# A change to a kernel

A Trainium2 kernel in raw Bass. Each change is traced through the code before it is run; then its result is given, and at the end why.

## The inputs

From the reference program:

~~~python
D_MODEL = 1024
BATCH = 1
SEQ = 256
DEPTH = 2
N_META = 16
CHUNK = 128
PAD = CHUNK - N_META
EPS = 1e-6
NEG_INF = -1e30
D_FF = 2816
FOX_HEADS = 8
FOX_DIM = 64
FOX_W = FOX_HEADS * FOX_DIM
GDN_HEADS = 4
GDN_DK = 128
GDN_DV = 128
GDN_CONV = 4
GDN_QKW = GDN_HEADS * GDN_DK
GDN_VW = GDN_HEADS * GDN_DV
GDN_QKV = 2 * GDN_QKW + GDN_VW
HYB_SIZES = (FOX_W, FOX_W, FOX_W, FOX_HEADS, GDN_QKV, GDN_HEADS, GDN_HEADS, GDN_VW)
HYB_IN = 3 * FOX_W + FOX_HEADS + GDN_QKV + 2 * GDN_HEADS + GDN_VW
MIX_W = FOX_W + GDN_VW
RWKV_HEAD = 64
RWKV_HEADS = D_MODEL // RWKV_HEAD
RWKV_DECAY_LORA = 64
RWKV_A_LORA = 64
RWKV_GATE_LORA = 160
RWKV_GN_EPS = 64e-5
_first_inputs = first_inputs
_narrow_inputs = first_inputs
ATTN_HEADS = 8
HEAD_DIM = 64
ATTN_W = ATTN_HEADS * 2 * HEAD_DIM
Q_BLOCK = 128
LRU_W = D_MODEL
LRU_BLOCKS = 8
LRU_BW = LRU_W // LRU_BLOCKS
LRU_C = 8.0
CONV_W = 4
N_BRANCH = 2
IN_COLS = 3 * ATTN_W + 2 * LRU_W + N_BRANCH * D_MODEL
PEER_HEADS = 8
N_KEYS = 128
def setup_inputs(seed=0):
    out = dict(first_inputs(seed))
    for name, value in second_inputs(seed + 1).items():
        if name != "x":
            out[name + "_2"] = value
    return out
def setup_inputs(seed=0):
    import zlib
    import numpy as np
    out = dict(_drawn_inputs(seed))
    spreads = {}
    factors = {'lambda_qk_2': 3.553,
     'subln_g_2': 29.877,
     'conv_b_2': 6.587,
     'gate_a_b_2': 23.674,
     'gate_x_b_2': 22.879}
    for name, (base, spread) in spreads.items():
        noise = np.random.default_rng([zlib.crc32(name.encode()), seed]).standard_normal(out[name].shape)
        drawn = base * np.exp(spread * noise) if base else spread * noise
        out[name] = __import__('jax').numpy.asarray(drawn.astype(out[name].dtype))
    for name, factor in factors.items():
        out[name] = (out[name] * factor).astype(out[name].dtype)
    return out
~~~

## The kernel

This version passes the check below. Parts that the changes do not touch are left out, as marked.

~~~python
import itertools
import math
from collections import namedtuple
from contextlib import ExitStack, contextmanager
import numpy as np
import concourse.bass as bass
from concourse import mybir
F32 = mybir.dt.float32
U32 = mybir.dt.uint32
ALU = mybir.AluOpType
ACT = mybir.ActivationFunctionType
AX = mybir.AxisListType.X
P = 128
D = 1024
KD = D // P
# ... lines 16 to 29 left out
TP = NC * C
# ... lines 31 to 33 left out
REGION = 5632
SLOT = REGION // 2
def named(**items):
    return namedtuple("Named", items)(**items)
def columns(spec):
    at, out = 0, {}
    for name, n in spec:
        out[name] = (at, n)
        at += n
    return out, at
VEC, NV = columns([
# ... lines 45 to 49 left out
CONST, NCONST = columns([
# ... lines 51 to 56 left out
def constant(cst, name, rows=slice(None), first=0, n=None):
    kept, early = cst
    at, wide = CONST[name]
    at, wide = at + first, wide if n is None else n
    return kept[rows, at:at + wide] if at < NKEPT else early[rows, at - NKEPT:at - NKEPT + wide]
def constants():
    c = np.zeros((P, NCONST), np.float32)
    def put(name, rows, value):
        at, n = CONST[name]
        c[rows, at:at + n] = value
# ... lines 67 to 72 left out
    put("levels", slice(None), np.concatenate(level, 1))
# ... lines 74 to 86 left out
    for name, first, heads, wide, value in (("sel", ROW_F, FOX_H, P, -8.0), ("sel_g64", ROW_A, GDN_H, C, 1.0),
                                            ("sel", ROW_A, GDN_H, P, 1.0), ("sel", ROW_B, GDN_H, P, 1.0),
                                            ("spread_one", 0, KD, P, 1.0), ("spread_two", 0, 2 * KD, P // 2, 1.0)):
        at, n = CONST[name]
        for h in range(heads):
            c[first + h, at + h * wide:at + (h + 1) * wide] = value
# ... lines 93 to 121 left out
class Weights:
    def __init__(self, nc, ctx):
        self.ring = ctx.enter_context(nc.sbuf_tensor("weight_ring", [P, 2 * REGION], F32))
        self.landed = [[ctx.enter_context(nc.semaphore(f"weights_landed_{r}{s}")) for s in range(2)] for r in range(2)]
    def slot(self, region, s, wide):
        at = region * REGION + s * SLOT
        return self.ring[:, at:at + wide]
    def first(self, eng, region, tile, wide):
        for s in range(2):
            eng.dma_start(self.slot(region, s, wide), tile(s)).then_inc(self.landed[region][s], 16)
    def rest(self, eng, region, tile, wide, count, tile_ready, per):
        with eng.Fori(1, count // 2) as i:
            for s in range(2):
                eng.wait_ge(tile_ready, (2 * i + s - 1) * per)
                eng.dma_start(self.slot(region, s, wide), tile(2 * i + s)).then_inc(self.landed[region][s], 16)
def vec(ctx_vec, name, first=0, n=None):
    at, wide = VEC[name]
    return ctx_vec[:, at + first:at + first + (wide if n is None else n)]
# ... lines 140 to 156 left out
def head_sums(pe, cst, src, tiles, heads_per_tile, out, done):
    rows = KD * heads_per_tile
    for m in range(tiles):
        pick = constant(cst, ("pick_one", "pick_two")[heads_per_tile - 1], first=rows - heads_per_tile * (m + 1), n=rows)
        mm = pe.matmul(out[0:rows, :], pick, src[:, m, :], start=(m == 0), stop=(m == tiles - 1))
    mm.then_inc(done, 1)
def spread_head(pe, cst, rows, m, heads_per_tile, out):
    n = KD * heads_per_tile
    spread = constant(cst, ("spread_one", "spread_two")[heads_per_tile - 1], slice(0, n), m * P, P)
    return pe.matmul(out, spread, rows[0:n, :], start=True, stop=True)
NORM = ("squares", "square_sum", "root", "normed")
def gemm_pe(pe, S, w, region, count, halves, rhs, banks, ktiles=KD, normed=None):
    with pe.Fori(0, count // 2) as i:
        for s in range(2):
            pe.wait_ge(w.landed[region][s], 16 * (i + 1))
# ... lines 172 to 180 left out
def first_block(nc, a, w, x, xn, cst, vcs, psum, psum_all):
    def const(name, rows=slice(None), first=0, n=None):
        return constant(cst, name, rows, first, n)
# ... lines 184 to 195 left out
    def load_rest(sp, g, count, tile_ready, per):
        w.rest(sp, g % 2, *plan[g], count, tile_ready, per)
        if g + 1 < len(plan):
            w.first(sp, (g + 1) % 2, *plan[g + 1])
    def ffn(g, n):
        with nc.sbuf_tensor(f"hidden_{n}", [P, KF, T], F32) as hid, \
# ... lines 202 to 204 left out
            with phase(nc, *NORM, "tile_ready", "bank_free", "gate_ready", shared=w.landed[g % 2]) as (block, S):
# ... lines 206 to 213 left out
                def _(act):
                    norm_act(act, S, x[:, :, :], sq[:, :, :], rs[:, :], banks[7], D)
# ... lines 216 to 221 left out
                def _(dve):
                    step = Steps(dve, S.dve_step)
                    dve.sem_inc(S.bank_free, 4)
# ... lines 225 to 231 left out
            with phase(nc, "tile_ready", "bank_free", shared=w.landed[(g + 1) % 2]) as (block, S):
# ... lines 233 to 241 left out
    def add_back(dve, S, count, scale, banks, halves):
        n = 2 * halves
        dve.sem_inc(S.bank_free, n)
# ... lines 245 to 251 left out
    def hold(pe, S, *waits):
        for sem, value in waits:
            pe.wait_ge(sem, value)
        pe.sem_inc(S.held, 1)
# ... lines 256 to 259 left out
    def solve_pe(pe, S, c, groups, b, banks_of):
        def products(s, out, left, right, done):
            first = stream_columns(groups, s).start
            for g in range(groups // STREAMS):
                for q in (slice(0, C), slice(C, P)):
                    mm = pe.matmul(out[q, g * C:(g + 1) * C], left(q, slice(first + g * C, first + (g + 1) * C)),
                                   right(q, slice(first + g * C, first + (g + 1) * C)), start=True, stop=True)
# ... lines 267 to 313 left out
    SOLVE = ("held", "xt_ready", "x_ready", "y_ready", "y_product", "xt_product", "x_product")
# ... lines 315 to 319 left out
    def hybrid(g):
# ... lines 321 to 323 left out
        with ExitStack() as cx:
# ... lines 325 to 327 left out
            rows = sb("rows", [P, TP])
# ... lines 329 to 335 left out
            with ExitStack() as c1:
# ... lines 337 to 341 left out
                with phase(nc, *NORM, "tile_ready", "bank_free", "side_weights", "v_ready", "v_read", "rows_ready", "conv_ready", "silu_ready", "held",
                           shared=w.landed[g % 2]) as (block, S):
# ... lines 344 to 347 left out
                    def _(act):
                        act.dma_start(wv[:, :, :], a["hyb_v"]).then_inc(S.side_weights, 16)
                        act.dma_start(wrow[:, :, :], a["hyb_rows"]).then_inc(S.side_weights, 16)
                        norm_act(act, S, x[:, :, :], sq[:, :, :], rs[:, :], banks[7], D)
# ... lines 352 to 368 left out
                    def _(dve):
                        step = Steps(dve, S.dve_step)
                        dve.sem_inc(S.bank_free, 4)
                        norm_dve(dve, S, step, x, xn, rs[:, :], vec(vcs, "mix_norm", 0, KD))
                        dve.memset(z[:, :, 0:PADC], 0.0)
                        dve.memset(rows[:, :], 0.0)
# ... lines 375 to 383 left out
                        with step.loop(3, 4 * CONV) as i3:
                            for b in take(i3 + 2):
                                i = 4 * i3 + b
                                dve.wait_ge(S.bank_free, 4 + 4 * (i3 + 2) + b + 1)
                                dve.sem_inc(S.held, 1)
# ... lines 389 to 392 left out
                                dve.sem_inc(S.conv_ready, 1)
                        list(take(5))
                        dve.wait_ge(S.rows_ready, 1)
                        step(dve.tensor_scalar(rows[0:64, 0:T], psum[4][0:64, 0:T], vec(vcs, "row_bias")[0:64, :],
# ... lines 397 to 402 left out
            with ExitStack() as c2:
# ... lines 404 to 409 left out
                with ExitStack() as c3:
# ... lines 411 to 414 left out
                    with phase(nc, "soft_ready", "tail_ready", "squares_ready", "root", "inverse", "spread", "spread_read", "bcast", "head_sums",
                               "cum_ready", "exp_ready", "tail_exp") as (block, S):
                        @block.vector
                        def _(dve):
# ... lines 419 to 423 left out
                            step(dve.scalar_tensor_tensor(out=t1[:, :], in0=rows[0:64, :], scalar=0.0, in1=t1[:, :], op0=ALU.max, op1=ALU.add))
# ... lines 425 to 454 left out
                        def _(act):
                            step = Steps(act, S.act_step)
                            step(act.activation(t2[:, :], rows[0:64, :], ACT.Abs))
# ... lines 458 to 486 left out
                with ExitStack() as c4:
                    sb4 = lambda n, shape: c4.enter_context(nc.sbuf_tensor(n, shape, F32))
# ... lines 489 to 494 left out
                    at = sb4("attn_t", [P, 2 * C])
# ... lines 496 to 504 left out
                    with phase(nc, *SOLVE, "chunk_in", "scores", "decays", "d_exp", "turned", "turned_in", "r_product", "r_ready",
                               "u_product", "u_ready", "o_product", "o_read", "s_product", "dve_held") as (block, S):
                        @block.vector
                        def _(dve):
# ... lines 509 to 511 left out
                            def take_in(c):
                                for dst, src in copies:
                                    dve.tensor_copy(dst[:, :, :], src[:, :, bass.ts(c, C)])
                                dve.tensor_copy(rc[:, 0, :], cum[:, bass.ts(c, C)])
                                dve.tensor_scalar(rc[:, 1, :], cum[:, bass.ts(c, C)], -1.0, None, ALU.mult).then_inc(S.chunk_in, 1)
                            def take_in_late(c):
                                dve.tensor_copy(qdc[:, :, :], qd[:, :, bass.ts(c, C)])
                                dve.tensor_copy(last_decay[:, :], eg[:, :, bass.ts(c, C)][:, :, C - 1:C].rearrange("p h o -> p (h o)"))
                            def chunk(c, more):
# ... lines 521 to 526 left out
                                step(dve.tensor_tensor(at[:, :], psum[0][:, 128:256], dmat[:, :], ALU.mult))
# ... lines 528 to 541 left out
                                dve.sem_inc(S.dve_held, 1)
# ... lines 543 to 545 left out
                                for odd, bank in ((0, 6), (1, 1)):
                                    last = dve.tensor_copy(ogp[:, :, odd, bass.ts(c, C)], psum[bank][:, 0:2 * C].rearrange("p (g i) -> p g i", g=2))
                                step(last)
                                dve.sem_inc(S.o_read, 1)
                            dve.sem_inc(S.o_read, 1)
# ... lines 551 to 564 left out
                        def _(pe):
                            with pe.Fori(0, NC) as c:
# ... lines 567 to 591 left out
                                for h, g_, q in heads:
                                    o = psum[(6, 1)[h % 2]][:, g_ * C:(g_ + 1) * C]
                                    pe.matmul(o, state[:, h, :], qdc[:, h, :], start=True, stop=False)
                                    mm = pe.matmul(o, U[q, g_, :], at[q, g_ * C:(g_ + 1) * C], start=False, stop=True)
# ... lines 596 to 721 left out
            with phase(nc, "tile_ready", "bank_free", shared=w.landed[(g + 1) % 2]) as (block, S):
# ... lines 723 to 731 left out
    def rwkv(g):
        banks = [b[:, 0:T] for b in psum]
        MU_R, MU_W, MU_K, MU_V, MU_A, MU_G = range(6)
        with ExitStack() as cx:
# ... lines 736 to 741 left out
            with ExitStack() as c0:
# ... lines 743 to 751 left out
                with phase(nc, *NORM) as (block, S):
                    @block.scalar
                    def _(act):
                        norm_act(act, S, x[:, :, :], mix[1][:, :, :], mix[0][:, 0, :], banks[7], D)
# ... lines 756 to 768 left out
                with ExitStack() as c1:
# ... lines 770 to 772 left out
                    w2a2 = sb("w2a2", [64, 2, D], c1)
                    g2 = sb("g2", [P, D], c1)
                    g2b = bonus[0:32, 4:8, :].rearrange("p m t -> p (m t)")[:, 0:D]
                    loads = ((w1[:, :, :], "rwkv_w1"), (a1[:, :, :], "rwkv_a1"), (g1[:, :, :], "rwkv_g1"), (w2a2[:, :, :], "rwkv_w2a2"),
                             (g2[:, :], "rwkv_g2a"), (g2b, "rwkv_g2b"))
                    for n, (dst, which) in enumerate(((r, MU_K), (k, MU_V), (v, MU_W))):
                        src, nxt = mix[n % 2], mix[(n + 1) % 2]
                        with phase(nc, "tile_ready", "bank_free", "lora_loads", shared=w.landed[(g + n) % 2]) as (block, S):
# ... lines 781 to 794 left out
                            def _(dve):
                                dve.sem_inc(S.bank_free, 4)
# ... lines 797 to 851 left out
                with ExitStack() as c2:
                    tmp = sb("rw_tmp", [P, KD, TP], c2)
                    with phase(nc, "kk_squares", "kk_sums", "kk_root", "kk_inverse", "kk_spread", "rk_ready", "rk_sums", "rk_read", "log_ready", "grown", "shifted", "exps") as (block, S):
                        @block.vector
                        def _(dve):
# ... lines 857 to 888 left out
                            dve.sem_inc(S.grown, 1)
# ... lines 890 to 920 left out
            with ExitStack() as c3:
                yt = v
                with ExitStack() as c4:
# ... lines 924 to 935 left out
                    with phase(nc, *SOLVE, "dve_held", "chunk_in", "scores", "scores_read", "turned", "turned_in", "rhs_product", "rhs_ready", "u_product",
                               "u_ready", "y_out", "y_read", "s_product", "scaled_ready") as (block, S):
                        @block.vector
                        def _(dve):
# ... lines 940 to 943 left out
                            def copy_doubled(at):
                                for name, src in (("b", a_), ("k", k), ("v", v)):
                                    for d in range(2):
                                        dve.tensor_copy(dup[name][:, :, d, :], src[:, :, at])
                            def copy_paired(at):
                                dve.tensor_copy(arc[:, :, 0:C], kk[:, :, at])
                                dve.tensor_copy(arc[:, :, C:2 * C], r[:, :, at]).then_inc(S.chunk_in, 1)
                            def chunk(c, more):
                                dve.tensor_copy(fac[:, 0, :], decay_mid[:, :, bass.ds(c, 1)].rearrange("p m o -> p (m o)"))
                                step(dve.tensor_copy(fac[:, 1, :], decay_end[:, :, bass.ds(c, 1)].rearrange("p m o -> p (m o)")))
# ... lines 954 to 968 left out
                                dve.sem_inc(S.dve_held, 1)
                                if more:
                                    copy_doubled(bass.ts(c + 1, C))
                                dve.wait_ge(S.y_out, c + 1)
                                dve.sem_inc(S.dve_held, 1)
                                if more:
                                    copy_paired(bass.ts(c + 1, C))
                                step(dve.tensor_copy(yt[:, :, bass.ts(c, C)], one(5)))
                                dve.sem_inc(S.y_read, 1)
                            dve.sem_inc(S.y_read, 1)
# ... lines 979 to 1071 left out
                with phase(nc, "tile_ready", "bank_free", shared=w.landed[(g + 3) % 2]) as (block, S):
# ... lines 1073 to 1087 left out
    with nc.sbuf_tensor("sq_f", [P, KD, T], F32) as sq, nc.sbuf_tensor("rs_f", [P, T], F32) as rs:
        with phase(nc, *NORM) as (block, S):
            @block.scalar
            def _(act):
                norm_act(act, S, x[:, :, :], sq[:, :, :], rs[:, :], psum[7][:, 0:T], D)
# ... lines 1093 to 1100 left out
QT = T2 // P
# ... lines 1102 to 1105 left out
PH, NKEYS, TOPK = 8, 128, 16
SETS = 2 * PH
BATCH = 4
BATCHES = TOPK // BATCH
# ... lines 1110 to 1113 left out
CONST2, NCONST2 = columns([("alibi", AH * T2), ("iota", TOPK), ("alpha", P)])
def constants2():
# ... lines 1116 to 1118 left out
    at, n = CONST2["alibi"]
    bias = np.where(rel[:, None, :] >= 0, -8.0 * slopes[None, :, None] * rel[:, None, :], 8 * NEG)
    c[:, at:at + n] = bias.reshape(P, n)
    at, n = CONST2["iota"]
    c[:, at:at + n] = np.arange(n)
    at, n = CONST2["alpha"]
    c[:, at:at + n] = ALPHA * np.eye(P)
    return c
def second_block(nc, a, w, h, spare, cst, psum, psum_all):
    with ExitStack() as ctx:
# ... lines 1129 to 1138 left out
        def vec2(name, first=0, n=None):
            at, wide = VEC2[name]
            return vcs[:, at + first:at + first + (wide if n is None else n)]
# ... lines 1142 to 1144 left out
        iota = cst2[:, CONST2["iota"][0]:CONST2["iota"][0] + TOPK]
        def layer_norm(gain, bias, sq, rs):
            with phase(nc, "sum", "centred", "squares", "variance", "root", "scaled", "biased") as (block, S):
# ... lines 1148 to 1157 left out
                def _(act):
# ... lines 1159 to 1162 left out
                    act.activation(rs, banks[1], ACT.Sqrt, bias=LN_EPS, scale=1.0 / D).then_inc(S.root, 1)
# ... lines 1164 to 1168 left out
                def _(dve):
                    step = Steps(dve, S.dve_step)
                    dve.wait_ge(S.sum, 1)
                    for k in range(KD):
                        dve.scalar_tensor_tensor(out=h[:, k, :], in0=banks[0], scalar=-1.0 / D, in1=h[:, k, :], op0=ALU.mult, op1=ALU.add).then_inc(S.centred, 1)
# ... lines 1174 to 1177 left out
        with nc.Fori(0, DEPTH) as l:
            tile = {n: (lambda i, n=n: a[n][l, i]) for n in ("w_in2", "br_attn", "br_lru", "w_out2", "peer_q")}
            with ExitStack() as mixer:
# ... lines 1181 to 1186 left out
                v = sb("v2t", [P, QT, D])
                xr, gr, gates = z[:, 16:24, PADC:], z[:, 24:32, PADC:], z[:, 32:48, PADC:]
                oa = sb("attn_out", [P, AH, T2])
                with nc.sbuf_tensor("wv2", [P, KD, D], F32) as wv:
                    with phase(nc, "tile_ready", "bank_free", "vectors", "v_weights", "v_ready", "soft_exp", "soft_log", "lam_sums", "lam_exp",
                               "constants", shared=w.landed[0]) as (block, S):
                        @block.sync
                        def _(sp):
                            sp.dma_start(vcs[:, :], a["vec2"][l]).then_inc(S.vectors, 16)
                            w.first(sp, 0, tile["w_in2"], W2)
                            w.rest(sp, 0, tile["w_in2"], W2, NQK // 2, S.tile_ready, 2)
                            w.first(sp, 1, late_tile, W2)
# ... lines 1199 to 1224 left out
                        def _(dve):
                            step = Steps(dve, S.dve_step)
                            step(dve.memset(z[:, :, 0:PADC], 0.0))
                            dve.sem_inc(S.bank_free, 4)
# ... lines 1229 to 1259 left out
                with ExitStack() as c1:
# ... lines 1261 to 1267 left out
                    with phase(nc, "late_ready", "late_read", "scores", "shifted", "exps", "probs", "turned", "turned_in", "attn_out", "attn_read", "o_squares", "o_sums",
                               "o_root", "o_inverse", "o_spread", shared=w.landed[1]) as (block, S):
                        @block.sync
                        def _(sp):
                            w.rest(sp, 1, late_tile, W2, (NZ - NQK) // 2, S.late_ready, 1)
                            w.first(sp, 0, tile["br_attn"], W2)
                        @block.tensor
                        def _(pe):
                            def late_product(t):
                                pe.wait_ge(w.landed[1][t % 2], 16 * (t // 2 + 1))
# ... lines 1278 to 1375 left out
                with ExitStack() as c2:
# ... lines 1377 to 1382 left out
                    with phase(nc, "gate_weights", "conv_ready", "gate_sums", "gate_in", "i_ready", "decays", "mult_ready", "roots", "gelu",
                               "branch_gates", "branch_ready", "branch_read", shared=w.landed[0]) as (block, S):
                        branch_banks = banks[4:8]
                        @block.sync
                        def _(sp):
                            sp.dma_start(wg[:, :, :, :], a["lru_w"][l]).then_inc(S.gate_weights, 16)
                            w.rest(sp, 0, tile["br_attn"], W2, KD // 2, S.branch_ready, 2)
                            w.first(sp, 1, tile["br_lru"], W2)
# ... lines 1391 to 1423 left out
                        def _(pe):
                            def branch(tiles):
                                for m in tiles:
                                    if m % 2 == 0:
                                        pe.wait_ge(w.landed[0][m // 2 % 2], 16 * (m // 4 + 1))
# ... lines 1429 to 1445 left out
                        def _(act):
# ... lines 1447 to 1453 left out
                            act.sem_inc(S.i_ready, 1)
# ... lines 1455 to 1462 left out
                for region, name, nxt, src in ((1, "br_lru", "w_out2", gr), (0, "w_out2", "peer_q", merged)):
                    with phase(nc, "tile_ready", "bank_free", shared=w.landed[region]) as (block, S):
                        @block.sync
                        def _(sp):
                            w.rest(sp, region, tile[name], W2, KD // 2, S.tile_ready, 2)
                            w.first(sp, 1 - region, tile[nxt], W2)
# ... lines 1469 to 1472 left out
                        def _(dve):
                            dve.sem_inc(S.bank_free, 4)
# ... lines 1475 to 1481 left out
                                        dve.tensor_tensor(z[:, m, PADC:], z[:, 32 + m, PADC:], z[:, 40 + m, PADC:], ALU.add).then_inc(S.bank_free, 1)
                                    else:
                                        dve.scalar_tensor_tensor(out=h[:, m, :], in0=h[:, m, :], scalar=ALPHA, in1=banks[b], op0=ALU.mult, op1=ALU.add).then_inc(S.bank_free, 1)
                layer_norm("ln1_g", "ln1_b", z[:, 8:16, PADC:], z[:, 16, PADC:])
            with ExitStack() as experts:
                sb = lambda n, shape, dt=F32: experts.enter_context(nc.sbuf_tensor(n, shape, dt))
                cuts = list(itertools.accumulate((0, SETS * NKEYS, 2 * T2, QT * 2 * NKEYS, TOPK * TOPK, 2 * TOPK * TOPK)))
                keys, query, keyed, cand, hot = (w.ring[:, cuts[n]:cuts[n + 1]] for n in range(5))
                keys = keys.rearrange("p (s k) -> p s k", s=SETS)
                query = query.rearrange("p (c t) -> p c t", c=2)
                keyed = keyed.rearrange("p (n c k) -> p n c k", n=QT, c=2)
                hot = hot.rearrange("p (a i j) -> p a i j", a=2, i=TOPK)
                query_bank = psum[4][:, :].rearrange("p (c t) -> p c t", c=2)
                key_bank = psum[5][:, :].rearrange("p (n c k) -> p n c k", n=QT, c=2)
                diag = alibi.rearrange("p h k -> p (h k)").rearrange("p (j t) -> p j t", j=TOPK)
                rows = sb("expert_rows", [P, TOPK, 2 * D])
                idx = sb("head_experts", [P, QT, TOPK], U32)
                dots = sb("dots", [P, QT, TOPK])
                wts = sb("head_weights", [P, QT, TOPK])
                probs = sb("best_exp", [P, QT, TOPK])
                stat = sb("peer_stat", [P, QT, 2])
                top = sb("top_v", [P, 2, TOPK])
                topi = sb("top_i", [P, 2, TOPK], U32)
                topf = sb("top_f", [P, 2, TOPK])
                best = sb("best", [P, TOPK])
                besti = sb("best_i", [P, TOPK], U32)
# ... lines 1508 to 1522 stand in the diff
                        w.rest(sp, 1, tile["peer_q"], W2, PH, S.query_ready, 1)
                        sp.wait_ge(S.keys_in, 16)
                    @block.gpsimd
                    def _(pool):
                        with pool.Fori(0, PH) as hd:
                            for n in range(QT):
# ... lines 1529 to 1542 stand in the diff
                        def first8(values, vals, idx_):
                            for v_, t_, _ in zip(values, vals, idx_):
                                last = dve.max(t_[:, 0:8], v_)
                            held(last)
                            for v_, t_, i_ in zip(values, vals, idx_):
                                last = dve.max_index(i_[:, 0:8], t_[:, 0:8], v_)
                            held(last)
                            for v_, t_, _ in zip(values, vals, idx_):
                                last = dve.match_replace(v_, t_[:, 0:8], v_, -3e38)
                            held(last)
                        def next8(values, vals, idx_):
                            for v_, t_, _ in zip(values, vals, idx_):
                                last = dve.max(t_[:, 8:16], v_)
                            held(last)
                            for v_, t_, i_ in zip(values, vals, idx_):
                                last = dve.max_index(i_[:, 8:16], t_[:, 8:16], v_)
                            held(last)
                        sets = lambda n: ([keyed[:, n, c, :] for c in range(2)], [top[:, c, :] for c in range(2)], [topi[:, c, :] for c in range(2)])
                        def find_keys(hd, n):
                            if n == 0:
                                dve.wait_ge(S.key_products, hd + 1)
                                dve.sem_inc(S.dve_held, 1)
                                dve.tensor_copy(keyed[:, :, :, :].rearrange("p n c k -> p (n c k)"), psum[5][:, :]).then_inc(S.scores_in, 1)
                                dve.wait_ge(S.scores_in, hd + 1)
                                dve.sem_inc(S.dve_held, 1)
                            first8(*sets(n))
                        def find_pairs(hd, n):
                            next8(*sets(n))
                            step(dve.tensor_copy(topf[:, :, :], topi[:, :, :]))
                            square = [P, TOPK, TOPK]
                            held(dve.tensor_tensor(cand.rearrange("p (i j) -> p i j", i=TOPK), top[:, 0, :].unsqueeze(2).to_broadcast(square),
                                                   top[:, 1, :].unsqueeze(1).to_broadcast(square), ALU.add))
                        def find_best(hd, n):
                            first8([cand], [best[:, :]], [besti[:, :]])
                            next8([cand], [best[:, :]], [besti[:, :]])
                        def find_experts(hd, n):
                            dve.tensor_scalar(pos[:, 0, :], besti[:, :], 4, None, ALU.logical_shift_right)
                            step(dve.tensor_scalar(pos[:, 1, :], besti[:, :], 15, None, ALU.bitwise_and))
                            step(dve.tensor_copy(posf[:, :, :], pos[:, :, :]))
                            cube = [P, 2, TOPK, TOPK]
                            step(dve.tensor_tensor(hot, posf[:, :, :].unsqueeze(3).to_broadcast(cube),
                                                   iota.unsqueeze(1).unsqueeze(1).to_broadcast(cube), ALU.is_equal))
# ... lines 1585 to 1593 stand in the diff
                            u = QT * hd + n
                            dve.wait_ge(S.exps, u + 1)
                            step(dve.tensor_reduce(stat[:, n, 0:1], probs[:, n, :], AX, ALU.add))
                            step(dve.reciprocal(stat[:, n, 1:2], stat[:, n, 0:1]))
# ... lines 1598 to 1604 stand in the diff
                                    pieces[b](hd + 1, n)
                                if after is not None:
                                    after(b)
                                dve.wait_ge(S.gelus, BATCHES * u + b + 1)
                                dve.scalar_tensor_tensor(out=wts[:, n, at], in0=dots[:, n, at], scalar=stat[:, n, 1:2], in1=probs[:, n, at],
# ... lines 1610 to 1620 stand in the diff
                                for n in range(QT):
                                    unit(2 * i + odd, n, True)
                        for n in range(QT):
                            unit(PH - 2, n, True)
                        def first_tile_out(b):
                            if b == 1:
                                dve.wait_ge(S.slot_free, TOPK * (QT * PH))
                                dve.tensor_copy(xt[:, 0, :], psum_all[:, 0:D]).then_inc(S.sums_in, 1)
                            if b == 3:
                                dve.wait_ge(S.out_turned, 1)
                                for half in range(2):
                                    dve.tensor_copy(h[:, 4 * half:4 * half + 4, 0:P], late_bank(0, half)).then_inc(S.out_in, 1)
                        unit(PH - 1, 0, False)
                        unit(PH - 1, 1, False, first_tile_out)
                        dve.wait_ge(S.slot_free, TOPK * (QT * PH + 1))
                        dve.tensor_copy(xt[:, 1, 0:512], sums(1, 0)).then_inc(S.sums_in, 1)
                        dve.wait_ge(S.out_turned, 2)
                        dve.tensor_copy(h[:, 0:4, P:2 * P], late_bank(1, 0)).then_inc(S.out_in, 1)
                        dve.wait_ge(S.out_in, 4)
                    @block.scalar
                    def _(act):
                        def take_query(hd):
                            act.wait_ge(S.query_ready, hd + 1)
                            act.wait_ge(S.key_products, hd)
                            act.activation(query, query_bank, ACT.Copy).then_inc(S.query_in, 1)
                        def exps(u, n):
                            act.wait_ge(S.shifted, u + 1)
                            act.activation(probs[:, n, :], probs[:, n, :], ACT.Exp).then_inc(S.exps, 1)
                        def unit(hd, n, take, ahead):
# ... lines 1650 to 1656 stand in the diff
                                for j in range(BATCH * b, BATCH * (b + 1)):
                                    act.activation(diag[:, j, :], ident, ACT.Copy, scale=wts[:, n, j:j + 1]).then_inc(S.diagonals, 1)
                                if take and n == 1 and b == 1:
                                    take_query(hd + 2)
                            if ahead:
                                exps(u + QT, n)
                        act.wait_ge(S.query_ready, 1)
                        act.activation(query, query_bank, ACT.Copy).then_inc(S.query_in, 1)
                        for n in range(QT):
                            act.wait_ge(S.x_turned, n + 1)
                            act.activation(xt[:, n, :], psum_all[:, 6 * 512:8 * 512], ACT.Copy).then_inc(S.x_in, 1)
                        take_query(1)
                        for n in range(QT):
                            exps(n, n)
                        with act.Fori(0, PH // 2 - 1) as i:
                            for odd in range(2):
                                for n in range(QT):
                                    unit(2 * i + odd, n, True, True)
                        for hd in (PH - 2, PH - 1):
                            for n in range(QT):
                                unit(hd, n, False, hd == PH - 2)
                        act.wait_ge(S.slot_free, TOPK * (QT * PH + 1))
                        act.activation(xt[:, 1, 512:D], sums(1, 1), ACT.Copy).then_inc(S.sums_in, 1)
                        act.wait_ge(S.out_turned, 3)
                        act.activation(h[:, 4:8, P:2 * P], late_bank(1, 1), ACT.Copy).then_inc(S.out_in, 1)
                    @block.tensor
                    def _(pe):
                        pe.sem_inc(S.slot_free, TOPK)
                        def find_query(hd, parity):
                            pe.wait_ge(w.landed[1][parity], 8 * (hd - parity) + 16)
                            wt = w.slot(1, parity, W2).rearrange("p (c k m) -> p c k m", c=2, k=KD)
                            for c in range(2):
                                for k in range(KD):
                                    mm = pe.matmul(query_bank[:, c, :], wt[:, c, k, :], h[:, k, :], start=(k == 0), stop=(k == KD - 1))
                            mm.then_inc(S.query_ready, 1)
                        def find_scores(hd):
                            pe.wait_ge(S.query_in, hd + 1)
                            for n in range(QT):
                                for c in range(2):
                                    mm = pe.matmul(key_bank[:, n, c, :], query[:, c, n * P:(n + 1) * P], keys[:, bass.ds(2 * hd + c, 1), :].rearrange("p o k -> p (o k)"),
                                                   start=True, stop=True)
                            mm.then_inc(S.key_products, 1)
                        def unit(hd, odd, n, ahead, last=False, after=None):
# ... lines 1700 to 1705 stand in the diff
                                mm.then_inc(S.slot_free, 1)
                                if ahead and n == 1 and j == BATCH - 1:
                                    pe.wait_ge(S.query_in, hd + 2)
                                    find_query(hd + 2, odd)
                                if ahead and n == 1 and j == 3 * BATCH - 1:
                                    pe.wait_ge(S.scores_in, hd + 2)
                                    find_scores(hd + 2)
                                if after is not None and j == 3 * BATCH - 1:
                                    after()
                        def turn_out(n, halves):
                            for half in halves:
                                for k in range(4 * half, 4 * half + 4):
                                    mm = pe.transpose(late_turn(n, k), xt[:, n, k * P:(k + 1) * P], ident)
                            mm.then_inc(S.out_turned, 1)
                        find_query(0, 0)
                        pe.wait_ge(S.keys_in, 16)
                        find_scores(0)
                        for n in range(QT):
                            if n:
                                pe.wait_ge(S.x_in, n)
                            for k in range(KD):
                                mm = pe.transpose(psum[6 + k // 4][:, (k % 4) * P:(k % 4 + 1) * P], h[:, k, n * P:(n + 1) * P], ident)
                            mm.then_inc(S.x_turned, 1)
                        pe.wait_ge(S.query_in, 1)
                        find_query(1, 1)
                        pe.wait_ge(S.x_in, QT)
# ... lines 1732 to 1751 left out
def tiles_of(wt, halves=1):
    k, m = wt.shape
    t = wt.reshape(k // P, P, m // (halves * P), halves, P)
    t = t.transpose(2, 1, 3, 0, 4)
    return np.ascontiguousarray(t).reshape(m // (halves * P), P, halves * k)
def by_feature(v):
    return np.asarray(v).reshape(-1, P).T
def lay_out_first(i):
    f = lambda n: np.asarray(i[n])
    hyb = f("hyb_w_in")[0]
    at = np.cumsum([0, 512, 512, 512, 8, 1536, 4, 4, 512])
    fq, fk, fv, ff, gqkv, ga, gb, gz = (hyb[:, at[n]:at[n + 1]] for n in range(8))
    rows = np.zeros((D, 96), hyb.dtype)
    rows[:, ROW_F:ROW_F + 8], rows[:, ROW_A:ROW_A + 4], rows[:, ROW_B:ROW_B + 4] = ff, ga, gb
# ... lines 1766 to 1768 left out
    wi = f("ffn_w_in").reshape(4, KD, P, 2, KF, P)
    by_k = lambda t: np.ascontiguousarray(t.reshape(-1, P, t.shape[1]).transpose(1, 0, 2))
    vecs = {
        "ffn_norm": by_feature(f("ffn_norm")), "mix_norm": by_feature(f("mix_norm")), "final_norm": by_feature(f("final_norm")),
        "conv": f("hyb_conv")[0].reshape(CONV, 12, P).transpose(2, 1, 0).reshape(P, 12 * CONV),
# ... lines 1774 to 1778 left out
    x0 = np.concatenate([f("meta"), f("x")[0]], 0)
    return {
        "x0": np.ascontiguousarray(x0.T.reshape(KD, P, T).transpose(1, 0, 2)),
        "vec": np.ascontiguousarray(np.concatenate([vecs[n] for n in VEC], 1)),
        "const": constants(),
        "ffn_in": np.ascontiguousarray(wi.transpose(0, 4, 2, 3, 1, 5)).reshape(4, KF, P, 2 * D),
        "ffn_out": np.stack([tiles_of(t) for t in f("ffn_w_out").reshape(4, FF, D)]),
        "hyb_in": tiles_of(np.concatenate([fq, fk, gqkv, gz], 1), 2),
        "hyb_v": by_k(fv), "hyb_rows": by_k(rows), "hyb_out": tiles_of(f("hyb_w_out")[0], 2),
# ... lines 1788 to 1790 left out
        "rwkv_w2a2": np.stack([f("rwkv_w2")[0], f("rwkv_a2")[0]], 1), "rwkv_g2a": f("rwkv_g2")[0][:P], "rwkv_g2b": f("rwkv_g2")[0][P:],
    }
def lay_out_second(i):
    f = lambda n: np.asarray(i[n + "_2"])
    w_in = f("w_in")
    cut = [w_in[:, :, n * D:(n + 1) * D] for n in range(7)]
    per_layer = []
    for l in range(DEPTH):
        lam_init = 0.8 - 0.6 * math.exp(-0.3 * l)
        col = lambda v: np.full((P, 1), v, np.float32)
        vecs = {
            "conv_w": by_feature(f("conv_w")[l]), "conv_b": by_feature(f("conv_b")[l]), "gate_a_b": by_feature(f("gate_a_b")[l]),
            "gate_x_b": by_feature(f("gate_x_b")[l]), "lambda": by_feature(f("lru_lambda")[l]), "ln1_g": by_feature(f("ln1_g")[l]),
            "ln1_b": by_feature(f("ln1_b")[l]), "ln2_g": by_feature(f("ln2_g")[l]), "ln2_b": by_feature(f("ln2_b")[l]),
            "subln_g": f("subln_g")[l][:, None], "lam_init": col(lam_init), "one_minus": col(1.0 - lam_init),
            "expert_base": col(float(l * NKEYS * NKEYS)),
            "lambda_qk": np.broadcast_to(f("lambda_qk")[l].reshape(1, -1), (P, 4 * AD)),
        }
        per_layer.append(np.concatenate([vecs[n] for n in VEC2], 1))
    each = lambda make: np.stack([make(l) for l in range(DEPTH)])
    by_k = lambda t: np.ascontiguousarray(t.reshape(-1, P, t.shape[1]).transpose(1, 0, 2))
    return {
        "const2": constants2(), "vec2": np.stack(per_layer),
        "w_in2": each(lambda l: tiles_of(np.concatenate([cut[n][l] for n in (0, 1, 3, 4, 5, 6)], 1), 2)),
        "w_v2": each(lambda l: by_k(cut[2][l])),
        "lru_w": np.ascontiguousarray(np.stack([f("gate_a_w"), f("gate_x_w")], 1).transpose(0, 3, 1, 2, 4)),
# ... lines 1817 to 1823 stand in the diff
        x = ctx.enter_context(nc.sbuf_tensor("x", [P, KD, T], F32))
        xn = ctx.enter_context(nc.sbuf_tensor("xn", [P, KD, T], F32))
        kept = ctx.enter_context(nc.sbuf_tensor("cst", [P, NKEPT], F32))
        w = Weights(nc, ctx)
        psum_all = ctx.enter_context(nc.psum_tensor("psum_all", [P, 8 * 512], F32))
        psum = [psum_all[:, n * 512:(n + 1) * 512] for n in range(8)]
        with nc.sbuf_tensor("vcs", [P, NV], F32) as vcs, nc.sbuf_tensor("early_cst", [P, NCONST - NKEPT], F32) as early:
            with phase(nc, "loaded") as (block, S):
                @block.sync
                def _(sp):
                    for to, source in ((x[:, :, :], a["x0"]), (kept[:, :], a["const"][:, 0:NKEPT]), (early[:, :], a["const"][:, NKEPT:NCONST]), (vcs[:, :], a["vec"])):
                        sp.dma_start(to, source).then_inc(S.loaded, 16)
                    w.first(sp, 0, lambda i: a["ffn_in"][0, i], 2 * KD * P)
                    sp.wait_ge(S.loaded, 4 * 16)
            first_block(nc, a, w, x, xn, (kept[:, :], early[:, :]), vcs[:, :], psum, psum_all)
        h = x[:, :, META:]
        spare = xn[:, :, :].rearrange("p k t -> p (k t)")[:, 0:QT * D]
        second_block(nc, a, w, h, spare, (kept[:, :], None), psum, psum_all)
        with phase(nc, "stored") as (block, S):
            @block.sync
            def _(sp):
                sp.dma_start(out, h).then_inc(S.stored, 16)
                sp.wait_ge(S.stored, 16)
def kernel(**inputs):
    import concourse.bacc as bacc
    from concourse.bass_utils import run_bass_kernel_spmd
# ... lines 1850 to 1860 left out
    return np.ascontiguousarray(y.transpose(2, 1, 0)).reshape(1, T2, D)
~~~

## The check

Each version is built for the chip and then run in the instruction-level simulator with its race detector on. The run must end, and the outputs must be finite and agree with the reference within bounds. A version can fail by a data race, a semaphore race, a deadlock, NaN or inf, wrong values, a read of memory that it has not written, or a refusal by the build. The simulator fills memory that was never written with NaN and refuses most reads of bytes that still belong to an earlier tile. The race detector takes semaphore waits and drains, with what follows from them, as order. Queue order serves between TensorE's matmuls and transposes, except in the row-tile case below; on another engine it does not order a compute instruction's write after an earlier compute instruction's read, whatever the distance. It also counts as data races, when nothing orders them, two engines on one PSUM bank and 32-partition quadrant, reads included; two matmuls from different row tiles of one tiling mode into one bank and quadrant; and two Pool instructions in which different Q7 cores both read or both write the same 16 partitions, the cores being counted from each operand's start partition. A wait on an engine's compute instruction covers its earlier compute instructions. Most reads of SBUF or PSUM bytes last written under another tensor's name are refused, padding included.

## Change 1, to the kernel above

~~~diff
--- before.py
+++ after.py
@@ -1508,15 +1508,15 @@
                 pos = sb("pos", [P, 2, TOPK], U32)
                 posf = sb("pos_f", [P, 2, TOPK])
                 pick = sb("pick", [P, 2, TOPK])
-                names = [f"landed_{s}" for s in range(TOPK)]
+                names = [f"{t}_landed_{s}" for t in "uv" for s in range(TOPK)]
                 sums = lambda n, half: psum[2 * n + half][:, :]
                 late_turn = lambda n, k: psum[4 + 2 * n + k // 4][:, (k % 4) * P:(k % 4 + 1) * P]
                 late_bank = lambda n, half: psum[4 + 2 * n + half][:, :].rearrange("p (k t) -> p k t", k=4)
                 with phase(nc, *names, "held", "dve_held", "found", "slot_free", "dotted", "gelus", "weights_ready", "diagonals", "shifted", "exps",
                            "keys_in", "query_ready", "query_in", "key_products", "scores_in", "x_turned", "x_in", "sums_in", "out_turned", "out_in",
                            gathers=True, shared=w.landed[1]) as (block, S):
-                    first = S.index(S.landed_0)
-                    landed = S[first:first + TOPK]
+                    first = S.index(S.u_landed_0)
+                    u_landed, v_landed = S[first:first + TOPK], S[first + TOPK:first + 2 * TOPK]
                     @block.sync
                     def _(sp):
                         sp.dma_start(keys[:, :, :], a["sub_keys"][l]).then_inc(S.keys_in, 16)
@@ -1529,14 +1529,17 @@
                                 u = QT * hd + n
                                 pool.wait_ge(S.found, u + 1)
                                 pool.sem_inc(S.held, 1)
-                                for j in range(TOPK):
-                                    pool.wait_ge(S.slot_free, u * TOPK + j + 1)
-                                    pool.sem_inc(S.held, 1)
-                                    pool.indirect_dma_start(out=rows[:, j, :], out_offset=None, in_=a["peer_uv"],
-                                                            in_offset=bass.IndirectOffsetOnAxis(ap=idx[:, n, j:j + 1], axis=0)).then_inc(landed[j], 16)
+                                for b in range(BATCHES):
+                                    for table, at, free, arrived in ((a["peer_u"], 0, S.dotted, u_landed), (a["peer_v"], D, S.slot_free, v_landed)):
+                                        for j in range(BATCH * b, BATCH * (b + 1)):
+                                            pool.wait_ge(free, u * TOPK + j + 1)
+                                            pool.sem_inc(S.held, 1)
+                                            pool.indirect_dma_start(out=rows[:, j, at:at + D], out_offset=None, in_=table,
+                                                                    in_offset=bass.IndirectOffsetOnAxis(ap=idx[:, n, j:j + 1], axis=0)).then_inc(arrived[j], 16)
                     @block.vector
                     def _(dve):
                         step = Steps(dve, S.dve_step)
+                        dve.sem_inc(S.dotted, TOPK)
                         def held(instruction):
                             step(instruction)
                             dve.sem_inc(S.dve_held, 1)
@@ -1585,9 +1588,9 @@
                             step(dve.tensor_tensor(hot, hot, topf[:, :, :].unsqueeze(2).to_broadcast(cube), ALU.mult))
                             step(dve.tensor_reduce(pick[:, :, :], hot, AX, ALU.add))
                             step(dve.scalar_tensor_tensor(out=pick[:, 0, :], in0=pick[:, 0, :], scalar=float(NKEYS), in1=pick[:, 1, :], op0=ALU.mult, op1=ALU.add))
+                        def publish(n):
                             step(dve.tensor_scalar(idx[:, n, :], pick[:, 0, :], vec2("expert_base"), None, ALU.add))
                             dve.sem_inc(S.found, 1)
-                        def shift(n):
                             dve.tensor_scalar(probs[:, n, :], best[:, :], best[:, 0:1], None, ALU.subtract).then_inc(S.shifted, 1)
                         pieces = (find_keys, find_pairs, find_best, find_experts)
                         def unit(hd, n, ahead, after=None):
@@ -1598,7 +1601,7 @@
                             for b in range(BATCHES):
                                 at = slice(BATCH * b, BATCH * (b + 1))
                                 for j in range(BATCH * b, BATCH * (b + 1)):
-                                    dve.wait_ge(landed[j], 16 * (u + 1))
+                                    dve.wait_ge(u_landed[j], 16 * (u + 1))
                                     row = rows[:, j, 0:D]
                                     dve.tensor_tensor_reduce(row, row, xt[:, n, :], 1.0, 0.0, ALU.mult, ALU.add, dots[:, n, j:j + 1]).then_inc(S.dotted, 1)
                                 if ahead:
@@ -1610,11 +1613,13 @@
                                                          op0=ALU.mult, op1=ALU.mult).then_inc(S.weights_ready, 1)
                             if ahead:
                                 dve.wait_ge(S.weights_ready, BATCHES * (u + 1))
-                                shift(n)
+                                for j in range(TOPK):
+                                    dve.wait_ge(v_landed[j], 16 * (u + 1))
+                                publish(n)
                         for n in range(QT):
                             for piece in pieces:
                                 piece(0, n)
-                            shift(n)
+                            publish(n)
                         dve.wait_ge(S.x_in, QT)
                         with step.loop(PH // 2 - 1, 2 * QT * 21) as i:
                             for odd in range(2):
@@ -1650,7 +1655,7 @@
                             u = QT * hd + n
                             for b in range(BATCHES):
                                 at = slice(BATCH * b, BATCH * (b + 1))
-                                act.wait_ge(S.dotted, u * TOPK + BATCH * (b + 1))
+                                act.wait_ge(S.dotted, (u + 1) * TOPK + BATCH * (b + 1))
                                 act.activation(dots[:, n, at], dots[:, n, at], ACT.Gelu_apprx_tanh).then_inc(S.gelus, 1)
                                 act.wait_ge(S.slot_free, u * TOPK + BATCH * (b + 1))
                                 act.wait_ge(S.weights_ready, BATCHES * u + b + 1)
@@ -1700,6 +1705,7 @@
                             u = QT * hd + n
                             for j in range(TOPK):
                                 pe.wait_ge(S.diagonals, u * TOPK + j + 1)
+                                pe.wait_ge(v_landed[j], 16 * (u + 1))
                                 for half in range(2):
                                     mm = pe.matmul(sums(n, half), diag[:, j, :], rows[:, j, D + half * 512:D + (half + 1) * 512],
                                                    start=False, stop=last and j == TOPK - 1)
@@ -1817,7 +1823,7 @@
         "br_attn": each(lambda l: tiles_of(f("w_br_attn")[l], 2)), "br_lru": each(lambda l: tiles_of(f("w_br_lru")[l], 2)),
         "w_out2": each(lambda l: tiles_of(f("w_out")[l], 2)), "peer_q": each(lambda l: tiles_of(f("peer_wq")[l], 2)),
         "sub_keys": np.ascontiguousarray(f("peer_subkeys").reshape(DEPTH, SETS, NKEYS, P).transpose(0, 3, 1, 2)),
-        "peer_uv": np.concatenate([f("peer_u").reshape(-1, D), f("peer_v").reshape(-1, D)], 1),
+        "peer_u": f("peer_u").reshape(-1, D), "peer_v": f("peer_v").reshape(-1, D),
     }
 def program(nc, a, out):
     with ExitStack() as ctx:
~~~

### Trace

1. The hunks, in order.
 - Names: 16 semaphores `landed_s` become 32, `u_landed_s` and `v_landed_s`, sliced out of `S`.
 - Pool: one gather of 2D columns per slot becomes a `peer_u` gather into `rows[:, j, 0:D]` and a `peer_v` gather into `rows[:, j, D:2D]`, alternating by batches of four, waiting on `S.dotted` and `S.slot_free`.
 - Vector: `dve.sem_inc(S.dotted, TOPK)` is added at the start.
 - `find_experts` loses the `idx` write. `publish` takes it, with `found` and the old `shift`.
 - The dot products wait on `u_landed`.
 - The end of a unit waits on all `v_landed`, then publishes.
 - ACT: the `dotted` threshold rises by 16.
 - PE: a `v_landed[j]` wait comes before each slot's matmuls.
 - Host: `peer_uv` becomes two tables.

2. Semaphore slices. `names` lists 16 u names, then 16 v names. `first = S.index(S.u_landed_0)`, so `S[first:first + TOPK]` is u and the next 16 are v, if the tuple keeps call order, which the old slice also needed. Sixteen more semaphores in a phase with about twenty other named ones, plus four ring semaphores, stay below the 256 on the core, of which some are reserved. Closed by that count, apart from the unseen steps and barriers.

3. Gather operands. Tables are `reshape(-1, D)`: 2 × 16384 = 32768 rows of 1024. The index is `pick + expert_base`, with base `l * 16384`, at most 32767. The output is `[P, 1024]` F32, matching a table row. `rows` is `[P, 16, 2*D]`, so `at + D` ends at 2048 at most. Each half is written before its readers: the Vector engine reads `0:D`, PE reads `D + half*512` to `D + (half+1)*512`. No SBUF tensor grows. Closed in bounds.

4. Does the shifted `dotted` count protect the u half? It starts at 16. Unit u adds 16, one per slot. The Pool wait is `u*16 + j + 1`.
 - u=0, j=0: needs 1, has 16.
 - u=1, j=0: needs 17, which is 16 plus the dot of unit 0, slot 0.
 - u=7, j=5: needs 118 = 16 + 6*16 + 6, that is unit 6, slot 5.
 - u=15, j=15: needs 256, the last dot of unit 14.
The dot's in-place write of `row` carries the increment, so both its read and its write are finished before the next u gather. ACT now waits for `(u+1)*16 + 4(b+1)`: unit 0, batch 0 needs 20, which is 16 plus four dots. Unit 15, batch 3 needs 272, the final total. Only the Vector engine raises `dotted`. Closed by the `.then_inc(S.dotted, 1)` line.

5. The v half. Pool waits for `slot_free` at `u*16 + j + 1`. PE starts it at 16 and adds one after both matmuls of a slot. For u=1, j=0 the value 17 means that unit 0's slot 0 has been consumed. PE reads after `pe.wait_ge(v_landed[j], 16 * (u + 1))`: 16 for unit 0, 128 for unit 7, 256 for unit 15. This wait is needed, since `diagonals` now proves only that the u half landed. It is present, so the read is ordered after all sixteen DMA increments.

6. Is `idx[:, n, :]` rewritten while a gather still reads it? In unit u the Vector engine has passed every `u_landed` wait at `16*(u+1)` by batch 3. `publish` comes after the sixteen `v_landed` waits at the same value. Unit 0 overwrites tile 0's indices for unit 2 after both of unit 0's sets landed; unit 13 does it for unit 15. `found` starts with 2 and gains 14, reaching 16, which meets Pool's last `u + 1 = 16`. Closed by the loop over `v_landed`.

7. Can two gathers on one `v_landed[j]` confuse a wait? Pool may enter unit u+1 early, since its `found` came from unit u-1. Once unit u's first dots and PE's slot 0 are done, the v gather of u+1 can raise `v_landed[0]` above 16(u+1) before the Vector engine reaches its publish wait. The DMA page of the Trainium skill warns that two DMAs in flight on one semaphore can fill each other's count. Here gather u+1 is issued only after `slot_free`, which follows PE's matmul, which follows PE's full wait for gather u. The two are never in flight together, so the value 16(u+1) comes only from gathers up to u. The Vector wait then passes late but on the right meaning. For `u_landed`, the next gather follows the Vector engine's own dot. The counts close; an unordered later increment remains the point to weigh.

8. Deadlock over Pool's single queue? Pool at unit u runs u0-3, v0-3, u4-7, v4-7 and so on. Dots 4-7 of unit u therefore need v0-3 issued, which need PE to pass slots 0-3 of unit u-1. PE needs ACT's diagonals of u-1, which need `weights_ready` of u-1, all given before the Vector engine starts unit u. PE's v data of u-1 were queued earlier. In unit 1, PE's j=3 `find_query(2)` needs `query_in` 2, from ACT's prelude `take_query(1)`. Its j=11 wait for `scores_in` 2 is met by `find_keys(1, 0)` in Vector unit 0. ACT's `take_query(2)` in unit 1, batch 1 needs PE's j=3 of unit 1, whose v gathers sit in batch 0. No cycle there.

9. The end of a unit. The Vector engine waits for `v_landed[15]` of u; that gather waits for PE to finish unit u-1, which depends on nothing later. ACT at the end of unit u waits for `shifted`, raised by `publish`; its diagonals for u are already issued, and unit u-1's too. In the middle, u=5: PE finishes unit 4, Pool issues v12-15 of unit 5, they land, publish runs, ACT takes exps for unit 7. At the end, units 14 and 15 do not publish; PE's waits cover their v gathers, and `first_tile_out` waits for 256, which is PE through unit 14. Progress holds.

10. Moved local data. `pick` stays live from batch 3 to `publish` in the same unit; the next unit writes it only in its own batch 3. The `idx` instruction still goes through `step`. `probs[:, n, :]` is still overwritten behind `weights_ready` at `4*(u+1)`. `best` is read in publish, and the next unit's steps come before its rewrite. One step moved from `find_experts` to `publish`, both run once per ahead unit, so the 21 per unit in `step.loop` stays. The prelude still runs one idx step per tile. Closed.

11. Other counts. Pool's `held` rises 33 times per unit, 528 in all; no printed line waits on it. `rows` halves have disjoint bytes, so v gathers and in-place dots do not overlap.

12. Weighing. No fault was found. The riskiest new access is the early v gather, unordered against the Vector engine's publish wait; it closes with `pool.wait_ge(free, u * TOPK + j + 1)` following PE's own full `v_landed` wait. The next risk is the `idx` rewrite, closed by the sixteen waits before `publish`. The forecast is a pass, with a semaphore complaint as the main alternative.

Verdict before the run: it passes the check (chance of passing: 80 in 100).

### Result

The version passed the check. It also gave the right result on a Trainium2 chip.

## Why change 1 passed

A near version failed with a data race:

~~~text
RaceCondition: Single-core race (core 0)
WRITE(head_experts) without proper synchronization with prior op READ(head_experts) that updates v_landed_12 to 16, but this WRITE only waited on v_landed_12 >= 0 since its last clear or decrement (6 increments before that are not counted).
Prior Instruction I-8864 :  PL DMACopy out=[dt.float32@expert_rows_set+25600:[[32768, 128], [1, 1024]]] in=[dt.float32@in_peer_v_dram_set:[[1024, 32768], [1, 1024]], dt.uint32@head_experts_set+12:[[32, 128], [1, 1]], R[Pool_last_index_8862]] queue=qPoolDynamic mode=Copy oob_is_err=True cce_op=AluOpType.bypass single_packet=False ant_dge_precooked=False  update:S[v_landed_12]+=16
[cut]
~~~

From that version to this one:

~~~diff
--- before.py
+++ after.py
@@ -1589,7 +1589,7 @@
                             step(dve.tensor_reduce(pick[:, :, :], hot, AX, ALU.add))
                             step(dve.scalar_tensor_tensor(out=pick[:, 0, :], in0=pick[:, 0, :], scalar=float(NKEYS), in1=pick[:, 1, :], op0=ALU.mult, op1=ALU.add))
+                        def publish(n):
                             step(dve.tensor_scalar(idx[:, n, :], pick[:, 0, :], vec2("expert_base"), None, ALU.add))
                             dve.sem_inc(S.found, 1)
-                        def shift(n):
                             dve.tensor_scalar(probs[:, n, :], best[:, :], best[:, 0:1], None, ALU.subtract).then_inc(S.shifted, 1)
                         pieces = (find_keys, find_pairs, find_best, find_experts)
@@ -1614,9 +1614,11 @@
                             if ahead:
                                 dve.wait_ge(S.weights_ready, BATCHES * (u + 1))
-                                shift(n)
+                                for j in range(TOPK):
+                                    dve.wait_ge(v_landed[j], 16 * (u + 1))
+                                publish(n)
                         for n in range(QT):
                             for piece in pieces:
                                 piece(0, n)
-                            shift(n)
+                            publish(n)
                         dve.wait_ge(S.x_in, QT)
                         with step.loop(PH // 2 - 1, 2 * QT * 21) as i:
~~~

The weakest place is the rewrite of `idx[:, n, :]`. Unit 0 rewrites tile 0's indices for unit 2 while unit 0's gathers may still be reading them. In the old kernel one gather per slot carried both halves, so the sixteen `dve.wait_ge(landed[j], 16 * (u + 1))` waits before `find_experts` proved every index read finished. After the split, `u_landed` says nothing of the last v gathers: Pool issues v12 to v15 after u12 to u15. What keeps it right is `dve.wait_ge(v_landed[j], 16 * (u + 1))` over all sixteen slots, with the `idx` write moved behind it into `publish`.

The near version wrote `idx` inside `find_experts`, in batch 3, without those waits. Its message names a write of `head_experts` against I-8864, a `peer_v` gather at index offset 12, so tile 0, slot 12, raising `v_landed_12` to 16: unit 0's gather. The write had waited only for 0. The writing instruction is cut off; it is likely unit 0's `idx` write for unit 2. The deciding rule is the message's: a write needs proper synchronization with the prior read, here a wait for that gather's increment. The DMA page of the Trainium skill agrees that only the full count of 16 means a DMA is done.

The trace in hindsight. The forecast was right. Step 6 decided it: it asks whether `idx` is rewritten while a gather still reads it and closes on the loop over `v_landed`. Step 12 ranks the early v gather above it, though the near run failed on the `idx` rewrite. The recounts hold: 118 = 16 + 96 + 6, 256 after unit 14, 272 for ACT's last wait, `found` 2 + 14 = 16, and 33 × 16 = 528. Step 2 relies on `S` keeping call order, and step 10 on `Steps`, whose code is left out. The pass settles, for the checker, step 7's doubt over a later increment meeting the `v_landed` wait and step 8's doubt over deadlock. The chip run gave the right result separately.

To carry over. When one gather is split into two that read the same index tile under separate semaphores, check that the next write of that tile waits for every gather of both sets, including those issued last.
